# A change to a kernel

A Trainium2 kernel in Tile. Each change is traced through the code before it is run; then its result is given, and at the end why.

## The inputs

From the reference program:

~~~python
D_MODEL = 1024
BATCH = 1
SEQ = 512
DEPTH = 1
SSD_EXPAND = 2
SSD_D_INNER = SSD_EXPAND * D_MODEL
SSD_HEAD_DIM = 64
SSD_N_HEADS = SSD_D_INNER // SSD_HEAD_DIM
SSD_N_GROUPS = 4
SSD_D_STATE = 128
SSD_CONV = 4
SSD_CHUNK = 128
SSD_CONV_DIM = SSD_D_INNER + 2 * SSD_N_GROUPS * SSD_D_STATE
ATT_HEAD_DIM = 64
ATT_N_HEADS = D_MODEL // ATT_HEAD_DIM
ATT_N_KV = 4
ATT_WINDOW = 128
ATT_BLOCK = 128
ATT_SCALE = ATT_HEAD_DIM ** -0.5
ROPE_THETA = 500000.0
ROPE_DIM = ATT_HEAD_DIM // 4
MOE_N_GROUPS = 8
MOE_EXPERTS_PER_GROUP = 8
MOE_N_EXPERTS = MOE_N_GROUPS * MOE_EXPERTS_PER_GROUP
MOE_TOP_K = 2
MOE_D_FF = 256
MOE_BLOCK = 128
RMS_EPS = 1e-6
COL_Z = SSD_D_INNER
COL_XBC = SSD_CONV_DIM
COL_DT = SSD_N_HEADS
COL_Q = ATT_N_HEADS * ATT_HEAD_DIM
COL_K = ATT_N_KV * ATT_HEAD_DIM
COL_V = ATT_N_KV * ATT_HEAD_DIM
COL_GATE = D_MODEL
IN_COLS = COL_Z + COL_XBC + COL_DT + COL_Q + COL_K + COL_V + 2 * COL_GATE
DEPTH_2 = 2
N_META = 16
BLOCK_Q = 128
SB_HEADS = 16
EPS = 1e-6
def setup_inputs(seed=0):
    out = dict(first_inputs(seed))
    for name, value in second_inputs(seed + 1).items():
        if name != "x":
            out[name + "_2"] = value
    return out
def setup_inputs(seed=0):
    import zlib
    import numpy as np
    out = dict(_drawn_inputs(seed))
    spreads = {}
    factors = {'ssd_norm_g': 2.845,
     'q_norm_g': 8.0,
     'k_norm_g': 7.701,
     'sinks': 64.0,
     'b_router_group': 4.063,
     'b_router_expert': 4.328,
     'kv_norm_g_2': 2.823,
     'kv_k_norm_g_2': 6.59,
     'b_norm_g_2': 5.737,
     'b_q_norm_g_2': 5.703,
     'b_subln_g_2': 3.027}
    for name, (base, spread) in spreads.items():
        noise = np.random.default_rng([zlib.crc32(name.encode()), seed]).standard_normal(out[name].shape)
        drawn = base * np.exp(spread * noise) if base else spread * noise
        out[name] = __import__('jax').numpy.asarray(drawn.astype(out[name].dtype))
    for name, factor in factors.items():
        out[name] = (out[name] * factor).astype(out[name].dtype)
    return out
~~~

## The kernel

This version passes the check below. Parts that the changes do not touch are left out, as marked.

~~~python
import math
from contextlib import ExitStack
import numpy as np
import concourse.bass as bass
import concourse.tile as tile
from concourse import mybir
F32 = mybir.dt.float32
F32R = mybir.dt.float32r
BF16 = mybir.dt.bfloat16
I32 = mybir.dt.int32
AF = mybir.ActivationFunctionType
ALU = mybir.AluOpType
AX = mybir.AxisListType
ET = mybir.EngineType
PSUM = bass.MemoryType.PSUM
DRAM = bass.MemoryType.DRAM
# ... lines 17 to 49 left out
class K:
    def __init__(self, ctx, tc, I, O):
        self.ctx, self.tc, self.nc, self.I, self.O = ctx, tc, tc.nc, I, O
# ... lines 53 to 58 left out
        self.st = ctx.enter_context(tc.tile_pool(name="st", bufs=1))
# ... lines 60 to 74 left out
    NS, slot = 48, 516
    CAP, GE = 48, 5
# ... lines 77 to 100 left out
        raw = self.st.tile([128, 2112], F32, tag="raw", bufs=self.NRAW, name="raw")
# ... lines 102 to 105 left out
        raw = self.load(src, w) if raw is None else raw
# ... lines 107 to 110 left out
        h = self.st.tile([128, 2112], F32R, tag="wh", bufs=self.NSPL, name="wh")
# ... lines 112 to 154 left out
    def bc_row(self, src, w, name):
        t = self.cp.tile([128, w], F32, name=name)
        self.nc.gpsimd.dma_start(t, bass.AP(tensor=src.tensor, offset=src.offset, ap=[[0, 128], [1, w]]))
# ... lines 158 to 162 left out
    def weave(self, main, fills, per_step):
        due = 0.0
        for w in main:
            due = min(due, 4.0) + (per_step if per_step is not None else w)
            while due > 0 and fills:
                c = next(fills[0], None)
# ... lines 169 to 180 left out
    def block1_body(self):
        nc, tc, I = self.nc, self.tc, self.I
        sm = self.sm
        self.tc.keep_in_program_order(nc.scalar.preload_act_table_set("natural_log_exp_and_others"))
        xt = []
        for t in range(4):
            xt.append([self.S(name="xa")[:, :512] for _ in range(2)])
            for i in range(2):
                nc.sync.dma_start(xt[t][i], I["x"][t * 128:(t + 1) * 128, 512 * i:512 * (i + 1)])
# ... lines 190 to 196 left out
        ph = [self.P() if k < 6 else self.PD() for k in range(8)]
        for t in range(4):
            for i in range(2):
                j = self.S(name="junk")
                nc.scalar.activation(j[:, :512], xt[t][i], AF.Square, accum_out=s2[:, t, i:i + 1])
            nc.vector.tensor_tensor(ss[:, t:t + 1], s2[:, t, 0:1], s2[:, t, 1:2], op=ALU.add)
            self.rsqrt(r1[:, t:t + 1], ss[:, t:t + 1], 1.0 / D, 1)
            for i in range(2):
                nc.vector.tensor_scalar(xt[t][i], xt[t][i], r1[:, t:t + 1], None, op0=ALU.mult)
            for k in range(8):
                nc.tensor.transpose(ph[k][:, t * 128:(t + 1) * 128], xt[t][k // 4][:, (k % 4) * 128:(k % 4 + 1) * 128], self.ident)
        hh, hl = [], []
        for k in range(8):
            hh.append(self.X("hh"))
            hl.append(self.X("hl"))
            self.split_to(hh[k], hl[k], ph[k], g1[:, k:k + 1])
        del xt
# ... lines 214 to 286 left out
        for n in range(4):
# ... lines 288 to 291 left out
            for t in range(4):
# ... lines 293 to 297 left out
                if n == 3:
                    if t == 2:
                        lg = [self.logits(q, x2[2 * q:2 * q + 2], N) for q in range(2)]
                        next(lg[0])
                    n2 = self.norm2(t, x2[t], N)
                    next(n2)
                    if t == 3:
                        next(lg[1])
                    self.rest([n2])
        self.h2_split(N, 0, 4)
        next(lg[0])
        next(lg[1])
# ... lines 310 to 312 left out
    def norm2_prep(self):
        nc, sm, I = self.nc, self.sm, self.I
# ... lines 315 to 317 left out
        for i in range(2):
            src = I["norm2_g"]
            nc.sync.dma_start(N["g2"][i], bass.AP(tensor=src.tensor, offset=src.offset + 512 * i, ap=[[0, 128], [1, 512]]))
# ... lines 321 to 362 left out
        hT = []
# ... lines 364 to 396 left out
    def router(self):
        nc, pool, rt, CAP = self.nc, self.mt, self.rt, self.CAP
        lg = self.lg
        V = nc.vector
# ... lines 401 to 411 left out
        V.tensor_reduce(el, el4, axis=AX.X, op=ALU.add)
        v1, oh1, f1 = self.first_max(el, 8, "a")
        el2 = T([128, 4, 8], "el2")
        V.scalar_tensor_tensor(el2, oh1, NEG, el, op0=ALU.mult, op1=ALU.add)
        v2, oh2, f2 = self.first_max(el2, 8, "b")
        oh = T([128, 4, 8], "oh12")
        V.tensor_tensor(oh, oh1, oh2, op=ALU.add)
# ... lines 419 to 434 left out
        self.PV.tensor_tensor(e, gl, bc(gm, 8), op=ALU.subtract)
        self.PV.tensor_tensor(e2, v2, v1, op=ALU.subtract)
        nc.scalar.activation(e, e, AF.Exp)
        nc.scalar.activation(e2, e2, AF.Exp)
        self.pin(nc.scalar.preload_act_table_set("silu_and_others"))
        junk = T([128, 2, 4, 64], "jk")
        flat = lambda t: t.rearrange("p k t e -> p (k t) e")
        def pick(src, out):
            V.tensor_tensor(junk, OH, src, op=ALU.mult)
            V.tensor_reduce(out, flat(junk), axis=AX.X, op=ALU.add)
        row = lambda t: t.unsqueeze(1).unsqueeze(1).to_broadcast([128, 2, 4, 64])
        eid, rank, slot = T([128, 8], "eid"), K([128, 8], "rank"), T([128, 8], "slot")
        self.rank = [rank[:, 4 * k:4 * k + 4] for k in range(2)]
        V.tensor_scalar(fg, fg, 8.0 * CAP, 72.0 * CAP, op0=ALU.mult, op1=ALU.add)
        for k, f in enumerate((f1, f2)):
            V.scalar_tensor_tensor(eid[:, 4 * k:4 * k + 4], f, float(CAP), fg, op0=ALU.mult, op1=ALU.add)
        pick(pp[:, :256].rearrange("p (t e) -> p t e", t=4).unsqueeze(1).to_broadcast([128, 2, 4, 64]), rank)
        V.tensor_scalar(slot, rank, float(CAP), 8192.0, op0=ALU.is_ge, op1=ALU.mult)
        V.tensor_tensor(eid, eid, rank, op=ALU.add)
        V.tensor_tensor(slot, slot, eid, op=ALU.add)
        slots = K([128, 8, 16], "slots")
        self.slots = [slots[:, 4 * k:4 * k + 4] for k in range(2)]
        V.scalar_tensor_tensor(slots, self.iota[:, 0:16].unsqueeze(1).to_broadcast([128, 8, 16]), -float(CAP * self.GE), bc(slot, 16, 8), op0=ALU.mult, op1=ALU.add)
        yield
        V = self.PV
        cnt, sta, cum = K([128, 64], "cnt"), K([128, 64], "sta"), T([128, 64], "cum")
        self.cnt, self.sta = cnt, sta
        V.tensor_copy(cnt, pc[:, 0:64])
        V.tensor_tensor_scan(cum, self.ones[:, 0:64], cnt, 0.0, op0=ALU.mult, op1=ALU.add)
        V.tensor_tensor(sta, cum, cnt, op=ALU.subtract)
        sti = self.sti = K([1, 64], "sti", I32)
        V.tensor_copy(sti, sta[0:1])
        mxc = T([1, 1], "mxc")
        V.tensor_reduce(mxc, cnt[0:1], axis=AX.X, op=ALU.max)
        self.mxi = K([1, 1], "mxi", I32)
        V.tensor_copy(self.mxi, mxc)
        pg = T([128, 4], "pgr")
        V.tensor_reduce(pg, e, axis=AX.X, op=ALU.add)
        V.reciprocal(pg, pg)
        V.tensor_scalar(s, e2, 1.0, None, op0=ALU.add)
        V.reciprocal(s, s)
        gw = self.gw = [K([128, 4], "gw0"), K([128, 4], "gw1")]
        V.tensor_tensor(gw[0], s, pg, op=ALU.mult)
        V.tensor_tensor(gw[1], gw[0], e2, op=ALU.mult)
        ab = []
        for k in range(2):
            for t in range(4):
                A, B = [rt.tile([128, n], F32, tag="A" + x, bufs=8, name="A" + x) for x, n in (("a", CAP), ("b", 64))]
                V.tensor_scalar(A, self.iota[:, 0:CAP], self.rank[k][:, t:t + 1], None, op0=ALU.is_equal)
                V.tensor_scalar(B, OH[:, k, t], gw[k][:, t:t + 1], None, op0=ALU.mult)
                ab.append((A, B))
        yield
        pw = self.P()
        for i, (A, B) in enumerate(ab):
            self.pin(nc.tensor.matmul(pw[0:CAP, 0:64], lhsT=A, rhs=B, start=i == 0, stop=i == 7))
        self.wts = K([CAP, 64], "wts")
        V.tensor_copy(self.wts, pw[0:CAP, 0:64])
        yield
        junk = self.mp.tile([128, 512], F32, tag="lo", bufs=2, name="jk").rearrange("p (k t e) -> p k t e", k=2, t=4)
        pos = K([128, 8], "pos")
        self.pos = [pos[:, 4 * k:4 * k + 4] for k in range(2)]
        pick(row(sta), pos)
        V.tensor_tensor(pos, pos, rank, op=ALU.add)
    def moe(self):
        nc, tc, I, CAP = self.nc, self.tc, self.I, self.CAP
        V = nc.vector
        pool = tc.tile_pool
        with pool(name="mt", bufs=1) as self.mt, pool(name="mr", bufs=1) as self.mr, pool(name="mp", bufs=1) as self.mp, ExitStack() as ys:
            self.iota = self.mt.tile([128, 256], F32, name="iota")
            nc.sync.dma_start(self.iota, I["consts"][:, C_IOTA2:])
            self.moe_load(self.NRAW + self.NMP)
            rts = ExitStack()
            self.rt = rts.enter_context(pool(name="rt", bufs=1, side="right"))
            GE = self.GE
            NG = -(-64 // GE)
            self.xgs = [self.mp.tile([128, 8, GE, 64 + CAP], F32R, name=f"xg{i}") for i in range(2)]
            for xg in self.xgs:
                nc.gpsimd.memset(xg[:, :, :, CAP:64].bitcast(F32), 0.0)
            steps = self.router()
            next(steps)
# ... lines 515 to 525 stand in the diff
            for e in range(64):
                g, i = divmod(e, GE)
                A = (xg[:, :, i], W)
                p = self.PD()
                self.expert_m(A, p, 0)
                if e > 1:
                    h = self.expert_t(old)
                self.expert_m(A, p, 1)
                if e == 1:
                    h = self.expert_t(old)
                if e < 63:
                    W = self.expert_w(e + 1)
                if e == 0:
                    next(steps)
                    rts.close()
                    yS = self.yS = ys.enter_context(pool(name="yp", bufs=1)).tile([128, 8, 1088], F32, name="yS")
                    self.pin(nc.gpsimd.memset(yS, 0.0))
                if g < NG - 1:
                    next(x, None)
                sg = self.expert_l(e, p)
                if i == GE - 1:
                    xg = self.xgs[(g + 1) % 2]
                    if g < NG - 2:
                        x = self.group(g + 2)
                        next(x)
                if e == 2:
                    next(steps, None)
                if e:
                    self.expert_d(h, e - 1)
                old = sg
                if e == 4:
                    self.overflow()
                if e == 59:
                    self.h2 = None
                    self.xs.close()
                    self.hp = self.ctx.enter_context(pool(name="hp", bufs=1, side="right"))
                    hT = [self.hp.tile([128, T2], F32, tag="h", bufs=8, name="hT") for _ in range(8)]
                    PT = self.combine_begin(hT)
            self.expert_d(self.expert_t(old), 63)
            self.combine(hT, PT)
        return hT
# ... lines 567 to 573 stand in the diff
        yield
        V = nc.vector
        xg = self.xgs[g % 2]
        for k in range(0, 8, 2):
            p = self.P()
            for i in range(2):
                for t in range(4):
                    for j, x in enumerate(self.h2):
                        self.pin(nc.tensor.matmul(p[:, 256 * i:256 * i + 256], lhsT=x[2 * t + k // 4][:, (k % 4 + i) * 128:(k % 4 + i + 1) * 128], rhs=perm[:, t],
                                                  start=t == 0 and j == 0, stop=t == 3 and j == 1))
            p4 = p.rearrange("p (k c) -> p k c", k=2)[:, :, 0:CAP * GE].rearrange("p k (e c) -> p k e c", e=GE)
            nc.scalar.activation(xg[:, k:k + 2, :, 0:CAP], p4, AF.Copy)
            V.tensor_tensor(xg[:, k:k + 2, :, 64:64 + CAP], p4, xg[:, k:k + 2, :, 0:CAP].bitcast(F32), op=ALU.subtract)
            yield
    def combine_begin(self, hT):
        nc, I = self.nc, self.I
        V = nc.vector
        with self.tc.tile_pool(name="x2p", bufs=1, side="right") as xp:
            x2 = [self.moe_tile() for _ in range(2)]
            x2 = [x2[t // 2][:, t % 2 * 1024:t % 2 * 1024 + 1024] for t in range(4)]
            mt = xp.tile([16, 1024], F32, name="meta")
# ... lines 595 to 601 stand in the diff
                    A = xp.tile([128, 128], F32, tag="dg", bufs=2, name="dg")
                    V.tensor_scalar(A, self.ident, self.pos[k][:, t:t + 1], None, op0=ALU.mult)
                    nc.tensor.matmul(pr[:, 128 * t:128 * t + 128], lhsT=self.ones, rhs=A, start=True, stop=True)
                self.evac(prow[:, 512 * k:512 * k + 512], pr)
            for k in range(8):
                p = self.P()
                for t in range(4):
                    nc.tensor.transpose(p[:, t * 128:(t + 1) * 128], x2[t][:, k * 128:(k + 1) * 128], self.ident)
                nc.scalar.activation(hT[k][:, 16:528], p, AF.Copy)
            pm = self.P()
            for k in range(8):
                nc.tensor.transpose(pm[:, k * 16:(k + 1) * 16], mt[:, k * 128:(k + 1) * 128], self.ident[0:16, 0:16])
            for k in range(8):
                nc.scalar.activation(hT[k][:, 0:16], pm[:, k * 16:(k + 1) * 16], AF.Copy)
        NG = -(-64 // self.GE)
        PT = self.xgs[NG % 2].rearrange("p k a b -> p (k a b)")[:, 0:4096].rearrange("p (q c) -> p q c", q=8)
        for q in range(8):
            c = self.c[:, C_PIO + q:C_PIO + q + 1]
            V.tensor_scalar(PT[:, q], prow[:, 0:512], c, None, op0=ALU.is_equal)
            V.scalar_tensor_tensor(PT[:, q], prow[:, 512:1024], c, PT[:, q].bitcast(F32), op0=ALU.is_equal, op1=ALU.add)
        return PT
    def combine(self, hT, PT):
        nc = self.nc
        V = nc.vector
        with self.tc.tile_pool(name="cb", bufs=1, side="right") as cb:
            def turn(k):
                Y = [cb.tile([128, 1024], F32R, tag=x, bufs=2, name=x) for x in ("yh", "yl")]
                for h in range(2):
                    p = self.P()
                    for q in range(4):
                        a = 512 * h + 128 * q
                        nc.tensor.transpose(p[:, q * 128:(q + 1) * 128], self.yS[:, k, a:a + 128], self.ident)
                    hs = slice(512 * h, 512 * h + 512)
                    self.split_to(Y[0][:, hs], Y[1][:, hs], p)
                return Y
            def product(k, Y):
                p = self.PD()
                for q in range(8):
                    for i in range(2):
                        nc.tensor.matmul(p, lhsT=Y[i][:, q * 128:(q + 1) * 128], rhs=PT[:, q], start=q == 0 and i == 0, stop=q == 7 and i == 1)
                V.tensor_tensor(hT[k][:, 16:528], hT[k][:, 16:528], p, op=ALU.add)
            Y = turn(0)
            for k in range(8):
                Yn = turn(k + 1) if k < 7 else None
                product(k, Y)
                Y = Yn
    def overflow(self):
        nc, tc, I, CAP = self.nc, self.tc, self.I, self.CAP
        NB, NM = 1024 // CAP + 1, 511 // CAP + 1
        V = nc.vector
# ... lines 652 to 658 stand in the diff
        idx = self.c[:, C_IOTA:C_IOTA + 64]
        with tc.If(full > CAP):
            with tc.tile_pool(name="ov", bufs=1) as ov:
                T = lambda shape, name, dt=F32: ov.tile(shape, dt, name=name)
                nb, cum, B = T([128, 64], "nb"), T([128, 64], "ocum"), T([128, 64], "oB")
                V.memset(nb, 0.0)
                for m in range(1, NM):
                    V.scalar_tensor_tensor(nb, self.cnt, float(CAP * m), nb, op0=ALU.is_gt, op1=ALU.add)
                V.tensor_tensor_scan(cum, self.ones[:, 0:64], nb, 0.0, op0=ALU.mult, op1=ALU.add)
                V.tensor_tensor(B, cum, nb, op=ALU.subtract)
                pio = self.c[:, C_PIO:C_PIO + 1]
                m1, m2, m3 = T([128, 64], "om1"), T([128, 64], "om2"), T([128, 64], "om3")
                V.tensor_scalar(m1, B, pio, None, op0=ALU.is_le)
                V.scalar_tensor_tensor(m2, cum, pio, m1, op0=ALU.is_gt, op1=ALU.mult)
                eb = T([128, 128], "oeb")
                V.memset(eb, 0.0)
                V.tensor_tensor(m1, m2, idx, op=ALU.mult)
                V.tensor_reduce(eb[:, 0:1], m1, axis=AX.X, op=ALU.add)
                V.tensor_scalar(m3, B, -1.0, None, op0=ALU.mult)
                V.tensor_scalar(m3, m3, pio, 1.0, op0=ALU.add, op1=ALU.add)
                V.scalar_tensor_tensor(m3, m3, float(CAP), self.sta, op0=ALU.mult, op1=ALU.add)
                V.tensor_tensor(m1, m2, m3, op=ALU.mult)
                V.tensor_reduce(eb[:, 32:33], m1, axis=AX.X, op=ALU.add)
                nc.tensor.transpose(pa[:, 0:128], eb, self.ident)
                ebi, sbi, nbi = T([1, NB], "oebi", I32), T([1, NB], "osbi", I32), T([1, 1], "onbi", I32)
                V.tensor_copy(ebi, pa[0:1, 0:NB])
                V.tensor_copy(sbi, pa[32:33, 0:NB])
                V.tensor_copy(nbi, cum[0:1, 63:64])
                junk = T([128, 4, 64], "ojk")
                places = []
                for k in range(2):
                    m, bp, pp = T([128, 4], f"om{k}"), T([128, 4], f"obp{k}"), T([128, 4], f"opp{k}")
                    places.append((bp, pp))
                    V.tensor_scalar(m, self.rank[k], float(CAP), None, op0=ALU.is_ge)
                    for j in range(2, NM):
                        V.scalar_tensor_tensor(m, self.rank[k], float(CAP * j), m, op0=ALU.is_ge, op1=ALU.add)
                    V.tensor_tensor(junk, self.OH[k], B.unsqueeze(1).to_broadcast([128, 4, 64]), op=ALU.mult)
                    V.tensor_reduce(bp, junk, axis=AX.X, op=ALU.add)
                    V.scalar_tensor_tensor(bp, m, -1.0, bp, op0=ALU.add, op1=ALU.add)
                    V.scalar_tensor_tensor(pp, m, -float(CAP), self.rank[k], op0=ALU.mult, op1=ALU.add)
                    V.tensor_scalar(m, m, 0.0, 4096.0, op0=ALU.is_equal, op1=ALU.mult)
                    V.tensor_tensor(pp, pp, m, op=ALU.add)
                    for t in range(4):
                        A = ov.tile([128, CAP], F32, tag="oA", bufs=2, name="oA")
                        V.tensor_scalar(A, idx[:, 0:CAP], pp[:, t:t + 1], None, op0=ALU.is_equal)
                        Rt = ov.tile([128, NB], F32, tag="oR", bufs=2, name="oR")
                        V.tensor_scalar(Rt, idx[:, 0:NB], bp[:, t:t + 1], self.gw[k][:, t:t + 1], op0=ALU.is_equal, op1=ALU.mult)
                        nc.tensor.matmul(tab[0:CAP, 0:NB], lhsT=A, rhs=Rt, start=k == 0 and t == 0, stop=k == 1 and t == 3)
                wt = T([CAP, NB], "owt")
                V.tensor_copy(wt, tab[0:CAP, 0:NB])
                ci = T([128, 1], "oci")
                V.memset(ci, 0.0)
                n = nc.values_load(nbi[0:1, 0:1], min_val=0, max_val=NB, skip_runtime_bounds_check_because="1024 rows fill 1024 / CAP further blocks at most")
                with tc.For_i(0, n, 1) as i:
                    ex = nc.values_load(ebi[0:1, bass.ds(i, 1)], engines=[ET.SP], min_val=0, max_val=63,
                                        skip_runtime_bounds_check_because="an expert's number")
                    so = nc.values_load(sbi[0:1, bass.ds(i, 1)], engines=[ET.DVE], min_val=0, max_val=1024,
                                        skip_runtime_bounds_check_because="a place among 1024 rows")
                    wc = ov.tile([CAP, 1], F32, name="owc")
                    V.tensor_copy(wc, wt[:, bass.ds(i, 1)])
                    perm = [ov.tile([128, CAP], F32, tag="opm", bufs=4, name="opm") for _ in range(4)]
                    inb = [ov.tile([128, 4], F32, name=f"oin{k}") for k in range(2)]
                    for k, (bp, pp) in enumerate(places):
                        V.tensor_scalar(inb[k], bp, ci, None, op0=ALU.is_equal)
                        for t in range(4):
                            A = perm[t] if k == 0 else ov.tile([128, CAP], F32, tag="oA", bufs=2, name="oA")
                            V.tensor_scalar(A, idx[:, 0:CAP], pp[:, t:t + 1], inb[k][:, t:t + 1], op0=ALU.is_equal, op1=ALU.mult)
                            if k:
                                V.tensor_tensor(perm[t], perm[t], A, op=ALU.add)
                    V.tensor_scalar(ci, ci, 1.0, None, op0=ALU.add)
                    for k in range(8):
                        for t in range(4):
                            for x, h2 in enumerate(self.h2):
                                nc.tensor.matmul(po[:, k * CAP:(k + 1) * CAP], lhsT=h2[2 * t + k // 4][:, (k % 4) * 128:(k % 4 + 1) * 128].bitcast(F32), rhs=perm[t],
# ... lines 733 to 754 stand in the diff
            e, j = self.morder.pop(0)
            raw = self.moe_tile()
            self.pin(self.nc.sync.dma_start(raw, self.I["w_moe"][e, j]))
            self.mw[e, j] = raw
    def moe_tile(self):
        x = (self.mn - 2) % (self.NRAW + self.NMP)
        pool, b = (self.mr, self.NMP) if x < self.NMP and self.mn > 1 else (self.st, self.NRAW)
        self.mn += 1
        return pool.tile([128, 2112], F32, tag="raw", bufs=b, name="mraw")[:, :2048]
    def moe_raw(self, e, j):
        while (e, j) not in self.mw:
            self.moe_load(1)
        return self.mw.pop((e, j))
    def expert_w(self, e):
        nc = self.nc
        first = e == 0
        W = []
        for i in range(2):
            raw = self.moe_raw(e, i)
            h, l = [self.st.tile([128, 2112], F32R, tag=x, bufs=self.NSPL, name="m" + x)[:, :2048] for x in ("wh", "wl")]
            for k, c in enumerate((slice(0, 1024), slice(1024, 2048))):
                x = nc.scalar.activation(h[:, c], raw[:, c], AF.Copy)
                if first:
                    self.pin(x)
                eng = nc.gpsimd if first or e == 1 and i and k else self.PV if e == 2 else nc.vector
                eng.tensor_tensor(l[:, c], raw[:, c], h[:, c].bitcast(F32), op=ALU.subtract)
            W.append((h.rearrange("p (k c) -> p k c", k=8), l.rearrange("p (k c) -> p k c", k=8)))
        return W
    def expert_m(self, A, p, i):
        xc, W = A
        for k in range(8):
            for j, w in enumerate(W[i]):
                self.pin(self.nc.tensor.matmul(p[0:64 + self.CAP, 256 * i:256 * i + 256], lhsT=xc[:, k, 0:64 + self.CAP], rhs=w[:, k], start=k == 0 and j == 0, stop=k == 7 and j == 1))
    def expert_l(self, e, p):
        nc, mp, CAP = self.nc, self.mp, self.CAP
        V = nc.vector
        lo = mp.tile([128, 512], F32, tag="lo", bufs=2, name="lo")[0:CAP]
        nc.scalar.activation(lo, p[64:64 + CAP, :], AF.Copy)
        V.tensor_tensor(lo, p[0:CAP, :], lo, op=ALU.add)
        sg = mp.tile([CAP, 256], F32, tag="sg", bufs=2, name="sg")
        nc.scalar.activation(sg, lo[:, 0:256], AF.Silu)
        V.scalar_tensor_tensor(sg, sg, self.wts[:, e:e + 1], lo[:, 256:512], op0=ALU.mult, op1=ALU.mult)
        return sg
    def expert_t(self, sg):
        nc, CAP = self.nc, self.CAP
        pt = self.P()
        for f in range(2):
            self.pin(nc.tensor.transpose(pt[:, f * CAP:(f + 1) * CAP], sg[:, f * 128:(f + 1) * 128], self.ident[0:CAP, 0:CAP]))
        hT = self.mp.tile([128, 2 * CAP], F32, tag="hT", bufs=2, name="hT")
        self.evac(hT, pt[:, :2 * CAP])
        return hT
    def expert_d(self, hT, e):
        nc, CAP = self.nc, self.CAP
        wd = self.moe_raw(e, 2)
        s = nc.values_load(self.sti[0:1, e:e + 1], engines=[ET.Activation], min_val=0, max_val=1024,
                           skip_runtime_bounds_check_because="a sum of counts that add up to 1024")
        py = self.P()
        for m in range(8):
            for f in range(2):
                self.pin(nc.tensor.matmul(py[:, m * CAP:(m + 1) * CAP], lhsT=wd[:, 1024 * f + 128 * m:1024 * f + 128 * m + 128],
                                          rhs=hT[:, f * CAP:(f + 1) * CAP], start=f == 0, stop=f == 1))
        nc.scalar.activation(self.yS[:, :, bass.ds(s, CAP)], py[:, :8 * CAP].rearrange("p (m c) -> p m c", m=8), AF.Copy)
    def sincos(self, posi):
        nc, sm = self.nc, self.sm
        pf = sm.tile([128, 4], F32, name="posf")
        nc.vector.tensor_copy(pf, posi)
        ang = sm.tile([128, 4, 8], F32, name="ang")
        inv = self.c[:, C_INVF:C_INVF + 8]
        for t in range(4):
            nc.vector.tensor_scalar(ang[:, t], inv, pf[:, t:t + 1], None, op0=ALU.mult)
        magic = 12582912.0
        c1 = 6.28125
        c2 = 0.00193500518798828125
        c3 = 2 * math.pi - c1 - c2
        out = []
        for q, name in ((0.25, "cos"), (0.0, "sin")):
            n = sm.tile([128, 4, 8], F32, name="rn" + name)
            r = sm.tile([128, 4, 8], F32, name=name)
            nc.vector.tensor_scalar(n, ang, 1.0 / (2 * math.pi), q, op0=ALU.mult, op1=ALU.add)
            nc.vector.tensor_scalar(n, n, magic, None, op0=ALU.add)
# ... lines 835 to 877 left out
        at = self.S(name="acT")
# ... lines 879 to 1230 left out
    def ssd_b(self, g, c, G, A, dskT):
# ... lines 1232 to 1236 left out
        py = self.P()
        for hf in range(2):
            m, bc = A["m", hf], A["bc"][hf]
            for j in range(4):
                jj = 4 * hf + j
                o = py[64 * (jj % 2):64 * (jj % 2) + 64, (jj // 2) * 128:(jj // 2 + 1) * 128]
# ... lines 1243 to 1256 left out
        for i in range(4):
            x = G["xs"][i][:, ct]
            nc.vector.scalar_tensor_tensor(x, x, dskT[:, 4 * g + i:4 * g + i + 1],
                                           py[:, i * 128:(i + 1) * 128], op0=ALU.mult, op1=ALU.add)
# ... lines 1261 to 1298 left out
        nc, I = self.nc, self.I
# ... lines 1300 to 1307 left out
        hT, N = self.layer_a(hT, gcol["a_norm_g"], gcol["mlp_g0"])
        N = self.mlp(hT, N, 0)
        del hT
        hT, N = self.layer_b(N, gcol["b_norm_g"], gcol["kv_norm_g"], gcol["mlp_g1"])
# ... lines 1312 to 1335 left out
    def norm_end(self, N, tiles, row=True):
        nc, sm = self.nc, self.sm
        V = nc.vector
# ... lines 1339 to 1368 left out
        wh, wl = W
# ... lines 1370 to 1377 left out
        wh, wl = W
# ... lines 1379 to 1385 left out
        V = self.nc.vector
# ... lines 1387 to 1420 left out
        hT = [self.H8() for _ in range(8)]
# ... lines 1422 to 1442 left out
    def out_proj(self, src, k0, k1, xh, xl, hT, spans, off, out=None, N=None):
        V = self.nc.vector
# ... lines 1445 to 1458 left out
        V = self.nc.vector
# ... lines 1460 to 1494 left out
        V = nc.vector
# ... lines 1496 to 1499 left out
        st = 0 if b < 2 else 256
# ... lines 1501 to 1516 left out
        V.tensor_scalar(tt, zz, 40.0, None, op0=ALU.min)
        nc.scalar.activation(tt, tt, AF.Exp)
        nc.scalar.activation(tt, tt, AF.Ln, bias=1.0)
        V.tensor_tensor(tt, tt, zz, op=ALU.max)
# ... lines 1521 to 1527 left out
        V = nc.vector
        hg, j = head
        z, t, sh, sl, st, pad, nk, n = S.pop(("a", j, b))
# ... lines 1531 to 1561 left out
        nc, I = self.nc, self.I
        V = nc.vector
# ... lines 1564 to 1640 left out
    def layer_b(self, N, bg, kvg, g1):
        nc, I = self.nc, self.I
        V = nc.vector
# ... lines 1644 to 1652 left out
        V.tensor_scalar(qg, qg, 0.125, None, op0=ALU.mult)
# ... lines 1654 to 1664 left out
        def both(a, b):
            for x in a:
                next(b, None)
# ... lines 1668 to 1687 left out
        def attn():
            todo, outs = [], []
            def step():
                h, i, w = todo.pop(0)
                self.diff_T(h, i, w)
                if i == 3:
                    need(names[(None, 0, 3, 4)[h // 2]] if h // 2 else None)
                    outs.append(self.diff_out(h, vt, sg, oh, ol))
                    next(outs[-1])
            def norm():
                if outs and next(outs[0], 1):
# ... lines 1699 to 1719 left out
        hT = [ho[k] if k < 4 else self.H8() for k in range(8)]
# ... lines 1721 to 1726 left out
        V = self.nc.vector
# ... lines 1728 to 1738 left out
        nc, sm, I = self.nc, self.sm, self.I
        V = nc.vector
# ... lines 1741 to 1746 left out
        V.tensor_reduce(s, pr, axis=AX.X, op=ALU.add)
# ... lines 1748 to 1750 left out
        V.tensor_scalar(lam, lam, init, None, op0=ALU.add)
# ... lines 1752 to 1754 left out
    def qk_proj(self, wsrc, half, xs, tiles, tk, g, late=None):
# ... lines 1756 to 1769 left out
        V = nc.vector
# ... lines 1771 to 1799 left out
    def diff_scores(self, h, i, qT, kT, lam):
        nc, sm = self.nc, self.sm
        V = nc.vector
# ... lines 1803 to 1807 left out
        ds = sm.tile([128, 2, 2], F32, tag="dds", bufs=3, name="dds")
# ... lines 1809 to 1827 left out
        for m in range(2):
            for x, (a, b) in enumerate(spans):
                nc.scalar.activation(pr[m][:, a:b], ps[m, x][:, :b - a], AF.Exp, bias=nm[:, m:m + 1], accum_out=ds[:, m, x:x + 1])
        if ns == 2:
            V.tensor_reduce(dd, ds, axis=AX.X, op=ALU.add)
            V.reciprocal(dd, dd)
        else:
            V.reciprocal(dd, ds[:, :, 0])
# ... lines 1836 to 1854 left out
        V = nc.vector
# ... lines 1856 to 1873 left out
        V.tensor_tensor(t, r, r, op=ALU.mult)
        V.scalar_tensor_tensor(t, sq, -0.5, t, op0=ALU.mult, op1=ALU.mult)
        V.scalar_tensor_tensor(r, t, 1.5, r, op0=ALU.add, op1=ALU.mult)
        V.tensor_tensor(r, o, r, op=ALU.mult)
# ... lines 1878 to 1885 left out
def layout(i):
# ... lines 1887 to 1924 left out
    a["w_moe"] = m
# ... lines 1926 to 1959 left out
~~~

## The check

Each version is built for the chip and then run in the instruction-level simulator with its race detector on. The run must end, and the outputs must be finite and agree with the reference within bounds. A version can fail by a data race, a semaphore race, a deadlock, NaN or inf, wrong values, a read of memory that it has not written, or a refusal by the build. The simulator fills memory that was never written with NaN and refuses most reads of bytes that still belong to an earlier tile. Tile gives a tile its slot at its first write; tiles of one tag take their slots in the order in which the code first writes them, while other ready work may be reordered; a deadlock over slots is found when the kernel is built.

## Change 1, to the kernel above

~~~diff
--- before.py
+++ after.py
@@ -515,11 +515,10 @@
             x = self.group(0)
             next(x)
             next(steps)
-            x1 = self.group(1)
-            next(x1)
             for _ in x:
                 pass
-            x = x1
+            x = self.group(1)
+            next(x)
             W = self.W0
             old = None
             xg = self.xgs[0]
@@ -567,7 +566,7 @@
     def group(self, g):
         nc, CAP, GE = self.nc, self.CAP, self.GE
         V = self.PV
-        perm = self.mp.tile([128, 4, 256], F32R, tag="perm", bufs=2, name="perm")
+        perm = self.mp.tile([128, 4, 256], F32R, tag="perm", bufs=1, name="perm")
         for t in range(4):
             V.tensor_scalar(perm[:, t], self.iota, self.slots[0][:, t, g:g + 1], None, op0=ALU.is_equal)
             V.scalar_tensor_tensor(perm[:, t], self.iota, self.slots[1][:, t, g:g + 1], perm[:, t].bitcast(F32), op0=ALU.is_equal, op1=ALU.add)
@@ -595,7 +594,7 @@
             for t in range(4):
                 nc.sync.dma_start(x2[t], self.x2_d[t * 128:(t + 1) * 128])
             nc.sync.dma_start(mt, I["meta"])
-            prow = self.mp.tile([128, 4, 256], F32R, tag="perm", bufs=2, name="prow").rearrange("p a b -> p (a b)").bitcast(F32)
+            prow = self.mp.tile([128, 4, 256], F32R, tag="perm", bufs=1, name="prow").rearrange("p a b -> p (a b)").bitcast(F32)
             for k in range(2):
                 pr = self.P()
                 for t in range(4):
@@ -652,7 +651,7 @@
         full = nc.values_load(self.mxi[0:1, 0:1], min_val=0, max_val=512,
                               skip_runtime_bounds_check_because="a token goes to an expert once at most")
         pa, tab, ph, pq, py, po = [self.P() for _ in range(6)]
-        w = self.moe_tile()
+        w = self.mp.tile([128, 4, 256], F32R, tag="perm", bufs=1, name="ow").rearrange("p a b -> p (a b)").bitcast(F32)
         hid = self.mp.tile([CAP, 256], F32, tag="sg", bufs=2, name="ohid")
         hT = self.mp.tile([128, 2 * CAP], F32, tag="hT", bufs=2, name="ohT")
         xt = self.mp.tile([128, 512], F32, tag="lo", bufs=2, name="oxt")[:, :8 * CAP]
@@ -733,22 +732,23 @@
                                                  start=t == 0 and x == 0, stop=t == 3 and x == 1)
                     V.tensor_copy(xt, po[:, :8 * CAP])
                     for j in range(2):
-                        nc.sync.dma_start(w, I["w_moe"][bass.ds(ex, 1), j].rearrange("o p c -> (o p) c"))
                         for k in range(8):
-                            nc.tensor.matmul(ph[0:CAP, 256 * j:256 * j + 256], lhsT=xt[:, k * CAP:(k + 1) * CAP], rhs=w[:, k * 256:(k + 1) * 256],
+                            if k % 4 == 0:
+                                nc.sync.dma_start(w, I["w_moe"][bass.ds(ex, 1), j, :, 256 * k:256 * k + 1024].rearrange("o p c -> (o p) c"))
+                            nc.tensor.matmul(ph[0:CAP, 256 * j:256 * j + 256], lhsT=xt[:, k * CAP:(k + 1) * CAP], rhs=w[:, k % 4 * 256:k % 4 * 256 + 256],
                                              start=k == 0, stop=k == 7)
-                    nc.sync.dma_start(w, I["w_moe"][bass.ds(ex, 1), 2].rearrange("o p c -> (o p) c"))
                     nc.scalar.activation(hid, ph[0:CAP, 0:256], AF.Silu)
                     V.scalar_tensor_tensor(hid, hid, wc, ph[0:CAP, 256:512], op0=ALU.mult, op1=ALU.mult)
                     for f in range(2):
                         nc.tensor.transpose(pq[:, f * CAP:(f + 1) * CAP], hid[:, f * 128:(f + 1) * 128], self.ident[0:CAP, 0:CAP])
                     V.tensor_copy(hT, pq[:, :2 * CAP])
-                    for m in range(8):
-                        for f in range(2):
-                            nc.tensor.matmul(py[:, m * CAP:(m + 1) * CAP], lhsT=w[:, 1024 * f + 128 * m:1024 * f + 128 * m + 128],
-                                             rhs=hT[:, f * CAP:(f + 1) * CAP], start=f == 0, stop=f == 1)
                     y = self.yS[:, :, bass.ds(so, CAP)]
-                    V.tensor_tensor(y, y, py[:, :8 * CAP].rearrange("p (m c) -> p m c", m=8), op=ALU.add)
+                    for f in range(2):
+                        nc.sync.dma_start(w, I["w_moe"][bass.ds(ex, 1), 2, :, 1024 * f:1024 * f + 1024].rearrange("o p c -> (o p) c"))
+                        for m in range(8):
+                            nc.tensor.matmul(py[:, m * CAP:(m + 1) * CAP], lhsT=w[:, 128 * m:128 * m + 128],
+                                             rhs=hT[:, f * CAP:(f + 1) * CAP], start=True, stop=True)
+                        V.tensor_tensor(y, y, py[:, :8 * CAP].rearrange("p (m c) -> p m c", m=8), op=ALU.add)
     NMP = 2
     def moe_load(self, n):
         for _ in range(n):
~~~

### Trace

1. The hunks, in order.
 - Hunk 1 (moe prologue): `group(1)` is created and first advanced after `group(0)` is drained, not before.
 - Hunk 2 (`group`): tag "perm" in pool `mp` goes from bufs=2 to bufs=1.
 - Hunk 3 (`combine_begin`): `prow`, same tag, bufs=1.
 - Hunk 4 (`overflow`): `w` leaves `moe_tile()` (tag "raw", 2048 columns) for tag "perm", 1024 fp32 columns, bufs=1.
 - Hunk 5 (overflow loop): five or more smaller DMAs into `w`, `k % 4` indices, and `py` evacuated once per `f` instead of accumulated in PSUM over `f`.

2. Prologue with one slot. `next(x)` on `group(0)` runs to the `yield` after the perm writes, so perm0 takes the only slot. `for _ in x: pass` then issues its trips k = 0, 2, 4, 6, each with matmuls `rhs=perm[:, t]`. Only afterwards does `x = self.group(1)`, `next(x)` write perm1. Could perm1 wait on something behind itself? All readers of perm0 stand before it in the code, and their output is evacuated by `nc.scalar.activation(xg...)` and the subtract, also before it. The slot frees, so the prologue closes.

3. Main loop, group 1. After the prologue, x has passed its first yield. At e = 0, 1, 2, 3 the line `next(x, None)` (g = 0, NG = 13, 0 < 12) runs k = 0, 2, 4, 6. At e = 4 it ends the generator. Every read of perm1 is issued by e = 3.

4. End of e = 4: i = 4 = GE-1, g = 0 < 11, so `x = self.group(2)` and `next(x)`. This writes perm2 by `V.tensor_scalar(perm[:, t], ...)` for t = 0..3 and stops at the yield. The slot passes from perm1 to perm2, which is possible. perm2's matmuls come from `next(x, None)` at e = 5, 6, 7, 8, in the code after the e = 4 iteration.

5. Same iteration, further down: `if e == 4: self.overflow()`. Here `w = self.mp.tile(..., tag="perm", bufs=1, name="ow")` is declared, and its first write is the DMA `nc.sync.dma_start(w, I["w_moe"][bass.ds(ex, 1), j, :, 256 * k:...])` at j = 0, k = 0, inside `tc.For_i` inside `tc.If(full > CAP)`. In code order the first writes of the tag are perm2, then w, then perm3 (e = 9). With one slot, w needs perm2 released, and perm2 is released only when its readers, the matmuls of e = 5..8, are done.

6. Can the scheduler move those readers ahead of the conditional block? Tile schedules an If as a discrete unit, so no outside matmul can be slipped between its instructions; the readers would have to go wholly in front of it. Their destination is `p = self.P()` in `group`. `overflow` takes `pa, tab, ph, pq, py, po = [self.P() for _ in range(6)]`, first written inside the block: `nc.tensor.transpose(pa...)`, `matmul(tab...)`, `matmul(po...)`, `matmul(ph...)`, `transpose(pq...)`, `matmul(py...)`. If all P() tiles share a tag, as the one helper suggests, group 2's p is first written only after those six. The body of `P` is left out, so a second route is needed.

7. Second route, through printed tags. The reader at e = 6 is k = 2 of group 2, at e = 8 it is k = 6. All carry `self.pin`, as do the matmuls of `expert_m` and `expert_t`; the body of `pin` is left out, though `block1_body` shows `keep_in_program_order` as the likely content. Independently, `lo` has bufs=2: `oxt` in overflow has tag "lo", `ohid` has tag "sg", `ohT` has tag "hT", each in `mp` and first written inside the block. By the tag order, `expert_l(5)`'s `lo` and `sg` and the later `hT` tiles must be first written after them. So expert 5's evacuation waits for the block. `PD` tiles p for later experts wait for that evacuation: `self.P() if k < 6 else self.PD()` in `block1_body` points to two PD slots, so by e = 7 `expert_m` has no slot. If the matmuls are held in program order, k = 6 of group 2 at e = 8 cannot be reached before the block.

8. The cycle: the block's DMA into w waits for the perm slot; the slot waits for group 2's matmuls; those wait for the P slots first written in the block, and for the experts whose `lo`, `sg` and `hT` follow the block's. Does the branch not being taken save it? No: slots are given when the kernel is built, whatever `full` is at run time.

9. Hunk 5, values. `rearrange("p a b -> p (a b)")` of [128, 4, 256] gives 1024 columns, 4096 bytes in each partition. For k = 0..3 the columns are 0..1023 of slab j; k = 4 reloads from 256·4 = 1024 and `k % 4 * 256` restarts at 0. Equal to the old reads.
 For the down product the half `1024 * f` holds `128 * m` at the old offset `1024 * f + 128 * m`. With `start=True, stop=True`, each m overwrites its 48 columns of `py`; y gains f = 0 and then f = 1. The Trainium skill says a first-flag matmul clears written bits but not data, so m = 1 does not harm m = 0. The sum is the same.

10. Ordering in hunk 5: each DMA rewrites w after matmuls have read it, and `py` is rewritten after VectorE's read for f = 0. Those are dependencies Tile tracks on tiles. The DMA destination is an fp32 view, and the matmul's other operands `xt` and `hT` are fp32 too. Nothing fails here.

11. Removing the `moe_tile()` call changes `self.mn` by one for later weights; the choice between `mr` and `st` and the count both come from the same counter, so the rotation simply shifts. It leaves out one raw tile, nothing waits on its slot.

12. `prow` at e = 59: group(12) is created at e = 54 (g = 10 < 11) and its matmuls are issued at e = 55..58. At e = 59, g = 11 fails `g < NG - 2`, so no perm is live when `prow` is written. That use of the single slot closes; only overflow's use falls between a perm's write and its reads.

13. Weighing: the values and the prologue are sound. The fault is `w` on the one-slot tag between `next(x)` of group 2 and that group's matmuls at e = 5..8, with the overflow's own PSUM and `mp` tiles holding those matmuls behind the block. It does not depend on data and would be met while the kernel is scheduled, before any simulated run. The forecast is a slot deadlock found by the build.

Verdict before the run: it deadlocks (chance of passing: 5 in 100).

### Result

The version deadlocked.

~~~text
DeadlockException: Deadlock detected!
Tile mraw_8927 (needed by I-8928, InstDMACopy from kernel.py::757) is waiting for a slot of tag 'raw' of pool 'st' (bufs=3); all of that tag's slots are held by mraw_8815, mraw_8917, mraw_8919.
Tile ow_8486 (needed by I-8490, BassTileConditionalBlock from kernel.py::659) is waiting for a slot of tag 'perm' of pool 'mp' (bufs=1); all of that tag's slots are held by perm_8443.
Tile mwh_8827 (needed by I-8829, InstActivation from kernel.py::776) is waiting for a slot of tag 'wh' of pool 'st' (bufs=2); all of that tag's slots are held by mwh_8431, mwh_8819.
If the tiles on a line above must be live at the same time, raise bufs= for their tag or give some of them another tag.
  line 1957, in kernel: build(nc, aps, out)
  line 1944, in build: with tile.TileContext(nc, schedule_with_timeline_sim=True) as tc, ExitStack() as ctx:
~~~

## Trying a fix

Steps 5 and 8 found it: `ow_8486`, needed by the conditional block, waits for the one slot of tag 'perm' in 'mp', held by `perm_8443`, group 2's matrix. The 'raw' and 'wh' lines are likely the weight chain stopped behind that block.

~~~diff
--- before.py
+++ after.py
@@ -545,7 +545,4 @@
                 if i == GE - 1:
                     xg = self.xgs[(g + 1) % 2]
-                    if g < NG - 2:
-                        x = self.group(g + 2)
-                        next(x)
                 if e == 2:
                     next(steps, None)
@@ -555,4 +552,7 @@
                 if e == 4:
                     self.overflow()
+                if i == GE - 1 and g < NG - 2:
+                    x = self.group(g + 2)
+                    next(x)
                 if e == 59:
                     self.h2 = None
~~~

At e = 4 perm1 has no reader left, so `w` can take the slot, and perm2 is first written after the block, with its matmuls at e = 5 to 8. One slot stays enough. Each later perm comes only after `expert_d`, before its first use. The order of the six P tiles and of `lo`, `sg` and `hT` stays. What remains is a second fault hidden in the smaller loads or in left-out helpers. Chance of passing: 88 in 100.

The patched version passed the check.

The patched version passes, so with `overflow` ahead of group 2's first `next(x)` the slots close and no second fault shows in the check; it was not run on a chip. The patch cures the fault. It gives up building group 2's matrix ahead of the block, and it moves the later groups' first `next(x)` behind `expert_d` too. Moving the `overflow` call alone above the `if i == GE - 1:` lines would likely do.

## Why change 1 failed

The deciding rule, stated under "The check", is that tiles of one tag take slots in the code order of their first writes. With one slot, all readers of the earlier tile have to stand in front of the later tile's first write or be free to move there.

Before the change `w` was a `moe_tile()` and "perm" had two slots, so the block asked nothing of group 2's matrix.

On a chip. The build stops while the instructions are being ordered, so no program exists and nothing reaches a chip.

The trace in hindsight. The forecast was right. Steps 4, 5 and 8 decided it, and they hold: perm2 is written at e = 4, `w` is next on the single slot, and the readers stand at e = 5 to 8. Steps 6 and 7, and with them the way step 8 closes the cycle, leaned on the left-out bodies of `P` and `pin` and on a guessed two PD slots. The message suggests an earlier stall than step 7's "by e=7": mwh_8431 still holds a 'wh' slot, so likely expert 5's `expert_m(A, p, 1)`, emitted after `expert_t(old)`, was already stuck. The patched version's pass bears out steps 2, 11 and 12 on the prologue with one slot, the weight rotation and `prow`. For steps 9 and 10 it shows that the split loads build; whether the run took the `full > CAP` branch, where they are, is not shown.

To carry over. When a one-slot tag gains another user, list the tag's first writes in code order and check that every reader of the earlier tile is emitted before the later tile's first write or is free to move ahead of it, especially where a generator has paused between writing and reading and the later user is a conditional block.
